# A change to a kernel

A Trainium2 kernel in Tile for eight cores. Each change is traced through the code before it is run; then its result is given, and at the end why.

## The inputs

From the reference program:

~~~python
D_MODEL = 1024
BATCH = 1
SEQ = 2048
DEPTH = 1
N_META = 16
BLOCK = 128
PAD = BLOCK - N_META
HEAD_DIM = 64
SB_HEADS = 8
SB_WIDTH = SB_HEADS * HEAD_DIM
SWA_Q_HEADS = 16
SWA_KV_HEADS = 2
SWA_GROUP = SWA_Q_HEADS // SWA_KV_HEADS
SWA_WIDTH = SWA_Q_HEADS * HEAD_DIM
SWA_KV_WIDTH = SWA_KV_HEADS * HEAD_DIM
WINDOW = 128
ROPE_THETA = 10000.0
RMS_EPS = 1e-6
SPLITS = (SB_WIDTH, SB_WIDTH, SB_WIDTH, SWA_WIDTH, SWA_KV_WIDTH, SWA_KV_WIDTH, SB_WIDTH, SWA_WIDTH, D_MODEL, D_MODEL)
IN_COLS = sum(SPLITS)
kernel_name = "hybrid_stickbreak_swa_sink_gated"
_drawn_inputs = setup_float32
def setup_float32(seed: int = 0) -> dict:
    key = jax.random.key(0)
    ks = jax.random.split(key, 10)
    f32 = jnp.float32
    x = jax.random.normal(ks[0], (BATCH, SEQ, D_MODEL), f32)
    meta_tokens = jax.random.normal(ks[1], (N_META, D_MODEL), f32)
    norm_gain = 1.0 + 0.02 * jax.random.normal(ks[2], (DEPTH, D_MODEL), f32)
    w_in = jax.random.normal(ks[3], (DEPTH, D_MODEL, IN_COLS), f32) * D_MODEL ** -0.5
    w_branch_sb = jax.random.normal(ks[4], (DEPTH, SB_WIDTH, D_MODEL), f32) * SB_WIDTH ** -0.5
    w_branch_swa = jax.random.normal(ks[5], (DEPTH, SWA_WIDTH, D_MODEL), f32) * SWA_WIDTH ** -0.5
    w_out = jax.random.normal(ks[6], (DEPTH, D_MODEL, D_MODEL), f32) * D_MODEL ** -0.5
    attn_sinks = jax.random.normal(ks[7], (DEPTH, SWA_Q_HEADS), f32)
    final_norm_gain = 1.0 + 0.02 * jax.random.normal(ks[8], (D_MODEL,), f32)
    return {"x": x, "meta_tokens": meta_tokens, "norm_gain": norm_gain, "w_in": w_in,
            "w_branch_sb": w_branch_sb, "w_branch_swa": w_branch_swa, "w_out": w_out,
            "attn_sinks": attn_sinks, "final_norm_gain": final_norm_gain}
def setup_float32(seed=0):
    import zlib
    import numpy as np
    out = dict(_drawn_inputs(seed))
    spreads = {}
    factors = {'meta_tokens': 4.942, 'norm_gain': 8.0, 'attn_sinks': 8.0, 'final_norm_gain': 3.0}
    for name, (base, spread) in spreads.items():
        noise = np.random.default_rng([zlib.crc32(name.encode()), seed]).standard_normal(out[name].shape)
        drawn = base * np.exp(spread * noise) if base else spread * noise
        out[name] = __import__('jax').numpy.asarray(drawn.astype(out[name].dtype))
    for name, factor in factors.items():
        out[name] = (out[name] * factor).astype(out[name].dtype)
    return out
def setup_inputs():
    return {k: jnp.asarray(v).astype(jnp.bfloat16) for k, v in setup_float32(0).items()}
~~~

## The kernel

This version passes the check below. Parts that the changes do not touch are left out, as marked.

~~~python
import numpy as np
import concourse.bass as bass
import concourse.tile as tile
from concourse import mybir
DT = mybir.dt
ALU = mybir.AluOpType
ACT = mybir.ActivationFunctionType
F32, BF16, F16 = DT.float32, DT.bfloat16, DT.float16
GROUPS = [list(range(8))]
NB = 16
T = 2176
PAD = 112
NEG = -1.0e30
O_SBQ, O_SBK, O_SBV, O_SWQ, O_SWK, O_SWV, O_SBZ, O_SWZ, O_GSB, O_GSW = (
    0, 512, 1024, 1536, 2560, 2688, 2816, 3328, 4352, 5376)
def input_shard_spec():
    return {"attn_sinks": (None, ("core_a", "core_b", "hbm"))}
def _tables():
    half = 32
    inv = 10000.0 ** (-np.arange(half, dtype=np.float64) / half)
    pos = np.arange(T, dtype=np.float64) - PAD
    ang = inv[:, None] * pos[None, :]
# ... lines 23 to 39 left out
_PRIO = dict(
# ... lines 41 to 116 left out
_PEN = 14
_ENG = dict(
# ... lines 119 to 154 left out
    at = {e: 0.0 for e in engines}
    at.update(X=0.0, ACT=1.1, DVE=1.6)
# ... lines 157 to 212 left out
def kernel(tc, ins, outs):
# ... lines 214 to 224 left out
    groups = [(14, 2), (12, 2), (10, 2), (8, 2), (6, 2), (4, 2), (2, 2), (0, 2)]
# ... lines 226 to 228 left out
    for q in qs:
        R = 128 // q
# ... lines 231 to 234 left out
    d_pack = nc.inline_tensor(np.concatenate(parts, 1), name="c_pack")
    pid = nc.sync.partition_id()
    from contextlib import ExitStack
    es = ExitStack()
    with es:
        cst = es.enter_context(tc.tile_pool(name="cst", bufs=1))
        big = es.enter_context(tc.tile_pool(name="big", bufs=1))
        wk = es.enter_context(tc.tile_pool(name="wk", bufs=2))
        sm = es.enter_context(tc.tile_pool(name="sm", bufs=4))
        psum = es.enter_context(tc.tile_pool(name="psum", bufs=1, space=bass.MemoryType.PSUM))
        bank_t = [psum.tile([128, 512], F32, name=f"bank{i}") for i in range(8)]
# ... lines 246 to 262 left out
        eg = es.enter_context(tc.tile_pool(name="eg", bufs=1))
        ecm = ExitStack()
        ea = ecm.enter_context(tc.tile_pool(name="ea", bufs=1))
        ew = ecm.enter_context(tc.tile_pool(name="ew", bufs=2))
        xrow = x[0].rearrange("(b r p) d -> p b r d", b=2, r=8)
        xs = [ea.tile([128, 1024], BF16, name=f"xs{i}") for i in range(3)]
        xnp = [ea.tile([128, 1024], F16, name=f"xn{i}") for i in range(3)]
        nc.sync.dma_start(out=xs[1][:, 0:512], in_=xrow[:, 0, bass.ds(pid, 1), 0:512])
        nc.sync.dma_start(out=xs[1][:, 512:1024], in_=xrow[:, 0, bass.ds(pid, 1), 512:1024])
        nc.sync.dma_start(out=xs[2][:], in_=xrow[:, 1, bass.ds(pid, 1), :])
        idp = cst.tile([128, 256], F16, name="idp")
        nc.gpsimd.dma_start(out=idp[:], in_=d_id[:, :])
        ident, perm = idp[:, 0:128], idp[:, 128:256]
        mhalf = cst.tile([128, 1], F32, name="mhalf")
        nc.gpsimd.memset(mhalf[:], -0.5)
        nc.vector.memset(xs[0][:], 0.0)
        gk = cst.tile([128, 8], BF16, name="gk")
        gkf = cst.tile([128, 8], F32, name="gkf")
# ... lines 281 to 283 left out
        wst = ea.tile([128, 8, 512], BF16, name="wst")
        wkst = ea.tile([128, 8, 256], BF16, name="wkst")
        csr = ea.tile([128, 3, 2, 128], F16, name="csr")
        xT = [ea.tile([128, 8, 128], F16, name=f"xT{i}") for i in range(3)]
        xg = [None, None]
        xg[0] = [eg.tile([128, 8, 512], F16, tag=f"eg{h}", name=f"xg0{h}") for h in range(2)]
        Wkv = ea.tile([128, 8, 256], F16, name="Wkv")
        KB = ea.tile([128, 2, 192], F16, name="KB")
        xg[1] = eg.tile([128, 8, 1024], F16, tag="eg2", name="xg1")
        W = ea.tile([128, 8, 512], F16, name="W")
        cs = ea.tile([128, 2, 2048], F16, name="cs")
        nc.sync.dma_start(out=gk[:], in_=ins["norm_gain"].rearrange("o (k p) -> p (o k)", p=128))
        nc.sync.dma_start(out=wst[:, :, 0:64], in_=wqkv[:, :, 0, bass.ds(pid * 64, 64)])
        nc.sync.dma_start(out=wst[:, :, 64:128], in_=wqkv[:, :, 1, bass.ds(pid * 64, 64)])
        nc.sync.dma_start(out=wst[:, :, 128:256], in_=wv[:, :, bass.ds(pid * 128 + O_SWQ, 128)])
        pack = cst.tile([128, int(offs[-1])], F32, name="pack")
        pk_ = [pack[:, int(offs[i]):int(offs[i + 1])] for i in range(len(parts))]
# ... lines 301 to 304 left out
        sink = cst.tile([128, 2], BF16, name="sink")
        nsink = cst.tile([128, 2], F32, name="nsink")
        smkb = [cst.tile([128, 2, 257], F32, name=f"smk{i}") for i in range(2)]
        gbq, fgq = {}, {}
        for q in qs:
            gbq[q] = cst.tile([128, 1024 // q], BF16, name=f"gbq{q}")
            fgq[q] = cst.tile([128, 1024 // q], BF16, name=f"fgq{q}")
        own = {}
        def after(dma, inst):
            tc.add_manual_dep(dma.ins, inst.ins.name, mybir.DependencyInfo(mybir.DependencyClass.Sync, mybir.DependencyReason.DATA), reason="load order")
        def nosync(inst, prev):
            tc.add_manual_dep(inst.ins, prev.ins.name, mybir.DependencyInfo(mybir.DependencyClass.NoSync, mybir.DependencyReason.DATA), reason="issue order")
            return inst
        sp_last = []
        def in_turn(d):
            nosync(d, sp_last[-1])
            sp_last.append(d)
        def later_loads(gate0):
            ds_ = [nc.sync.dma_start(out=wkst[:], in_=wv[:, :, O_SWK:O_SWK + 256]),
                   nc.sync.dma_start(out=csr[:, 1:3, :, :], in_=d_csr[128:, :, :].rearrange(
                       "(b r p) s c -> p b r (s c)", b=2, r=8)[:, :, bass.ds(pid, 1), :]),
                   nc.sync.dma_start(out=wst[:, :, 256:320], in_=wqkv[:, :, 2, bass.ds(pid * 64, 64)]),
                   nc.sync.dma_start(out=wst[:, :, 320:384], in_=wv[:, :, bass.ds(pid * 64 + O_SBZ, 64)]),
                   nc.sync.dma_start(out=wst[:, :, 384:512], in_=wv[:, :, bass.ds(pid * 128 + O_SWZ, 128)]),
                   nc.sync.dma_start(out=pack[:], in_=d_pack[:, :]),
                   nc.sync.dma_start(out=cs[:, :, 0:1024], in_=d_cst[:, :, 0:1024])]
            for d in ds_:
                after(d, gate0)
            return ds_[-2]
        XO = big.tile([128, 8, 256], BF16, name="XO")
        for lo, nb in groups:
            own[lo] = XO[:, lo // 2, :]
        def last_loads(gate1):
            for d in (nc.sync.dma_start(out=sink[:], in_=ins["attn_sinks"][0, :].partition_broadcast(128)),
                      nc.sync.dma_start(out=csr[:, 0, :, :], in_=d_csr[0:128, :, :])):
                after(d, gate1)
        def own_loads(gate2):
            ds_ = [nc.sync.dma_start(out=cs[:, :, 1024:2048], in_=d_cst[:, :, 1024:2048])]
            src = x[0].rearrange("(g r s) d -> r s g d", s=8, r=32)
            for jq in range(4):
                rs_, c_ = slice(jq * 32, jq * 32 + 32), slice(jq * 256, jq * 256 + 256)
                ds_.append(nc.sync.dma_start(out=XO[rs_, :, :], in_=src[:, bass.ds(pid, 1), :, c_].rearrange("r o g d -> r (o g) d")))
            for jq in range(4):
                rs_, c_ = slice(jq * 32, jq * 32 + 32), slice(jq * 256, jq * 256 + 256)
                ds_.append(nc.sync.dma_start(out=gbq[4][rs_, :], in_=ins["norm_gain"][0, c_].partition_broadcast(32)))
                ds_.append(nc.sync.dma_start(out=fgq[4][rs_, :], in_=ins["final_norm_gain"][c_].partition_broadcast(32)))
            for d in ds_:
                after(d, gate2)
            sp_last.append(ds_[-1])
        QT = big.tile([128, 2048], F16, name="QT")
        KT = big.tile([128, T], F16, name="KT")
        SQ = big.tile([128, 2, 2048], F16, name="SQ")
        V = big.tile([128, 17, 64], F16, name="V")
        SZ = big.tile([128, NB, 192], F16, name="SZ")
        OG = SZ[:].rearrange("p b c -> p (b c)").bitcast(BF16).rearrange("p (b c) -> p b c", b=NB)
        KVL = big.tile([128, 8, 2, 192], F16, name="KVL")
        KV0 = big.tile([128, 192], F16, name="KV0")
        HI, LO = 9 * 128, 8 * 128
        Ph = [big.tile([128, HI + 1], F32, name=f"Ph{i}") for i in range(2)]
        Pl = [big.tile([128, LO + 1], F32, name=f"Pl{i}") for i in range(2)]
        wh = [big.tile([128, HI], BF16, name=f"wh{i}") for i in range(2)]
        wl = [big.tile([128, LO], BF16, name=f"wl{i}") for i in range(2)]
        nc.vector.memset(KT[64:128, :], 0.0)
        nc.vector.memset(QT[64:128, :], 0.0)
        def rms_tail(ss_ap, n=1):
            ms = sm.tile([128, 4], F32, name="ms")
            nc.vector.tensor_scalar(ms[:, :n], ss_ap, 1.0 / 1024, 1e-6, ALU.mult, ALU.add)
            rs = sm.tile([128, 4], F32, name="rs")
            nc.gpsimd.tensor_tensor(rs[:, :n], ms[:, :n], mhalf[:].to_broadcast([128, n]), ALU.pow)
            return rs
        pst = {}
        def prep_a(i):
            xn = xnp[i]
            ss = sm.tile([128, 2], F32, name="hss", bufs=3)
            if i == 1:
                nc.scalar.activation(xn[:, 0:512], xs[i][:, 0:512], ACT.Square, accum_out=ss[:, 0:1])
                nc.vector.tensor_tensor_reduce(xn[:, 512:1024], xs[i][:, 512:1024], xs[i][:, 512:1024], 1.0, 1024e-6,
                                               ALU.mult, ALU.add, ss[:, 1:2])
            else:
                nc.scalar.activation(xn[:], xs[i][:], ACT.Square, accum_out=ss[:, 0:1])
            pst[i] = ss
        def prep_r(i):
            ss = pst[i]
            ms = sm.tile([128, 1], F32, name="hms", bufs=3)
            if i == 1:
                nc.vector.tensor_scalar(ms[:], ss[:, 0:1], ss[:, 1:2], 1.0 / 1024, ALU.add, ALU.mult)
            else:
                nc.vector.tensor_scalar(ms[:], ss[:, 0:1], 1.0 / 1024, 1e-6, ALU.mult, ALU.add)
            rs = pst[i] = sm.tile([128, 1], F32, name="hrs", bufs=3)
            nc.gpsimd.tensor_tensor(rs[:], ms[:], mhalf[:], ALU.pow)
        def prep_n(i, c0, c1, act=False):
            if act:
                nc.scalar.activation(xnp[i][:, c0:c1], xs[i][:, c0:c1], ACT.Copy, scale=pst[i][:, 0:1])
            else:
                nc.vector.tensor_scalar(xnp[i][:, c0:c1], xs[i][:, c0:c1], pst[i][:, 0:1], None, ALU.mult)
        def prep_c(i, k0=0, k1=8, act=False):
            pt = pbank([128, 8, 128], F16)
            for k in range(k0, k1):
                nc.tensor.transpose(pt[:, k, :], xnp[i][:, 128 * k:128 * (k + 1)], ident)
            if act:
                return nc.scalar.copy(xT[i][:, k0:k1, :], pt[:, k0:k1, :])
            return nc.vector.tensor_copy(xT[i][:, k0:k1, :], pt[:, k0:k1, :])
        def warm(n):
            wb = pbank([128, 256], F32)
            for _ in range(n):
                nc.tensor.matmul(wb, ident, idp[:], start=True, stop=True)
        hs = ExitStack()
        hc = hs.enter_context(tc.collective(replica_groups=GROUPS, shared_outs=[xg[0][0][:], xg[0][1][:], xg[1][:], KVL[:]], sems=4))
        def head_send(i, dst, src, pat):
            inc = hc.remote_dma_broadcast_einops(dst, src, remote_sem=hc.sems[i], **pat)
            hc.wait_inc(hc.sems[i], inc, acquire=[dst])
        def send_x0(h):
            head_send(h, xg[0][h][:], xT[1][:, 4 * h:4 * h + 4, :].rearrange("p k t -> p (k t)"), dict(repeat="R p c -> S p R c"))
        def send_x1():
            head_send(2, xg[1][:], xT[2][:].rearrange("p k t -> p (k t)"), dict(repeat="R p c -> S p R c"))
        def xgk(g, k):
            t, k = (xg[0][k // 4], k % 4) if g == 0 else (xg[1], k)
            return t[:, :, 128 * k:128 * k + 128]
        def fold(eng, dst, src, lo, hi):
            for k in range(8):
                if eng is nc.scalar:
                    eng.activation(dst[:, k, lo:hi], src[:, k, lo:hi], ACT.Copy, scale=gkf[:, k:k + 1])
                else:
                    eng.tensor_scalar(dst[:, k, lo:hi], src[:, k, lo:hi], gkf[:, k:k + 1], None, ALU.mult)
        KVS = ea.tile([128, 8, 2, 192], F16, tag="wkst", name="KVS")
        kst = {}
        def kv_a(i):
# ... lines 432 to 434 left out
            raw = ew.tile([128, 256], F16, name="rawk")
            nc.scalar.copy(raw[:], pk[:, :256])
            t1 = ew.tile([128, 128], F16, name="t1k")
            t2 = ew.tile([128, 128], F16, name="t2k")
# ... lines 439 to 442 left out
            kr = ew.tile([128, 2, 2, 64], F16, name="kr")
# ... lines 444 to 461 left out
        def kv(kb):
            if kb == 0:
                return KV0
            return KVL[:, (kb - 1) % 8, (kb - 1) // 8, :]
        tst = {}
        def t_mm(g, c, w0):
            pa = pbank([128, 512], F32)
            for k in range(8):
                nc.tensor.matmul(pa[:], W[:, k, w0:w0 + 128], xgk(g, k)[:, 4 * c:4 * c + 4, :],
                                 start=k == 0, stop=k == 7)
            return pa
        hp = {}
        def t_part(c, w0, h):
            if h == 0:
                hp[c, w0] = pbank([128, 512], F32)
            for k in range(4 * h, 4 * h + 4):
                nc.tensor.matmul(hp[c, w0], W[:, k, w0:w0 + 128], xgk(0, k)[:, 4 * c:4 * c + 4, :],
                                 start=k == 0, stop=k == 7)
        def proj_qk(g, c):
            c0 = 1024 * g + 512 * c
            pa = hp[c, 0]
            nc.scalar.copy(QT[0:64, c0:c0 + 512], pa[0:64, :])
            nc.vector.tensor_copy(KT[0:64, 128 + c0:640 + c0], pa[64:128, :])
        def proj_sq(g, c):
            pb = hp[c, 128]
            raw = ew.tile([128, 512], F16, name="raw")
            nc.scalar.copy(raw[:], pb[:])
            tst[g, c] = raw
        def proj_rope(g, c):
            c0 = 1024 * g + 512 * c
            sl = slice(c0, c0 + 512)
            raw = tst[g, c]
            pr = pbank([128, 512], F32)
            nc.tensor.matmul(pr[:], perm, raw[:], start=True, stop=True)
            t1 = ew.tile([128, 512], F16, name="t1")
            nc.vector.tensor_tensor(t1[:], raw[:], cs[:, 0, sl], ALU.mult)
            t2 = ew.tile([128, 512], F16, name="t2")
            nc.vector.tensor_tensor(t2[:], pr[:], cs[:, 1, sl], ALU.mult)
            nc.vector.tensor_tensor(SQ[0:64, 0, sl], t1[0:64, :], t2[0:64, :], ALU.add)
            nc.vector.tensor_tensor(SQ[64:128, 1, sl], t1[64:128, :], t2[64:128, :], ALU.add)
        def proj_r(g, r):
            b = 8 * g + r
            pa = pbank([128, 2, 256], F32)
            for i in range(2):
                for k in range(8):
                    nc.tensor.matmul(pa[:, i, :], xgk(g, k)[:, r + i, :], W[:, k, 256:512],
                                     start=k == 0, stop=k == 7)
            sg = ew.tile([128, 2, 192], F32, name="sg")
            nc.scalar.activation(sg[:], pa[:, :, 64:256], ACT.Tanh, scale=0.5)
            nc.vector.tensor_copy(V[:, b + 1:b + 3, :], pa[:, :, 0:64])
            nc.vector.scalar_tensor_tensor(SZ[:, b:b + 2, :], sg[:], 1.0, pa[:, :, 64:256], ALU.add, ALU.mult)
        def proj_meta():
            pa = pbank([128, 512], F32)
            for k in range(8):
                nc.tensor.matmul(pa[:, :128], W[:, k, 0:128], xT[0][:, k, :], start=k == 0, stop=k == 7)
            for k in range(8):
                nc.tensor.matmul(pa[:, 128:192], xT[0][:, k, :], W[:, k, 256:320], start=k == 0, stop=k == 7)
            nc.vector.tensor_copy(KT[0:64, 0:128], pa[64:128, :128])
            nc.vector.tensor_copy(V[:, 0, :], pa[:, 128:192])
        ng = len(groups)
        dims = {lo: (8 // nb, 128 * nb, 16 * nb) for lo, nb in groups}
        def half(t, k, lo):
            q, N, RW = dims[lo]
            n = N // 128
            return t[:, k % n, (k // n) * RW:(k // n) * RW + RW]
        sst = {}
        def sw_scores(b):
# ... lines 529 to 540 left out
        def sw_max(bs):
            nmx = sm.tile([128, 2, 2], F32, name="nmx", bufs=16)
            for i, b in enumerate(bs):
                smk = smkb[slot_of["smk", b]]
                mask = msw if b else msw0
                for h in range(2):
                    nc.vector.tensor_tensor_reduce(smk[:, h, 0:256], sst[b]["sc"][:, 256 * h:256 * h + 256], mask, -0.125,
                                                   nsink[:, h:h + 1], ALU.add, ALU.min, nmx[:, i, h:h + 1])
                sst[b]["smk"] = smk
            sst[bs] = nmx
        def sw_exp(bs):
            nmx = sst[bs]
            den = sm.tile([128, 2, 2], F32, name="den", bufs=16)
            for i, b in enumerate(bs):
                pe = wk.tile([128, 2, 258], BF16, name="pe", bufs=3)
                for h in range(2):
                    nc.scalar.activation(pe[:, h, 0:257], sst[b]["smk"][:, h, :], ACT.Exp, bias=nmx[:, i, h:h + 1],
                                         scale=-1.0, accum_out=den[:, i, h:h + 1])
                sst[b]["pe"] = pe
            sst[bs] = (den,)
        def sw_trans(b):
            st = sst[b]
            pt = pbank([128, 8, 128], BF16)
            for q in range(4):
                nc.tensor.transpose(pt[:, q, :], st["pe"][:, q // 2, 128 * (q % 2):128 * (q % 2) + 128], identb)
            pT = wk.tile([128, 4, 128], BF16, name="pT", bufs=3)
            nc.vector.tensor_copy(pT[:], pt[:, 0:4, :])
            st["pT"] = pT
        def sw_pv(bs):
            po = pbank([128, 4, 128], F32)
            for i, b in enumerate(bs):
                for h in range(2):
                    for s in range(2):
                        nc.tensor.matmul(po[:, i, 64 * h:64 * h + 64], sst[b]["pT"][:, 2 * h + s, :], kv(b + s)[:, 128:192],
                                         start=s == 0, stop=s == 1)
            sst[bs] = sst[bs] + (po,)
        def sw_inv(bs):
            (den,) = sst[bs]
            rd = sm.tile([128, 2, 2], F32, name="rd", bufs=16)
            nc.vector.reciprocal(rd[:, :len(bs)], den[:, :len(bs)])
            sst[bs] = (rd,)
        def sw_out(bs):
            rd, po = sst[bs]
            for i, b in enumerate(bs):
                for h in range(2):
                    c = slice(64 + 64 * h, 128 + 64 * h)
                    nc.vector.scalar_tensor_tensor(OG[:, b, c], po[:, i, 64 * h:64 * h + 64], rd[:, i, h:h + 1], SZ[:, b, c],
                                                   ALU.mult, ALU.mult)
        bst = {}
        def segs(b):
            nk = b + 2
            n_hi = (nk + 1) // 2
            i_ = bst[b]["i"]
            return ((nk - n_hi, nk, Ph[i_], wh[i_], HI), (0, nk - n_hi, Pl[i_], wl[i_], LO))
        def sb_z(b, i_):
            bst[b] = {"i": i_}
            nk = b + 2
            for k0, k1, P, w, ext in segs(b):
                off = ext - 128 * (k1 - k0)
                f0 = PAD if k0 == 0 else 0
                for c in range(k0, k1, 4):
                    lo = max(PAD, 128 * c)
                    hi = min(128 * (c + 4), 128 * k1)
                    z = pbank([128, 512], F32)
                    last = hi == 128 * nk
                    nc.tensor.matmul(z[:, :hi - lo], QT[:, 128 * b:128 * b + 128], KT[:, lo:hi], start=True, stop=not last)
                    if last:
                        nc.tensor.matmul(z[:, hi - lo - 128:hi - lo], identb, msb, start=False, stop=True)
                    p0 = off + lo - 128 * k0
                    nc.scalar.activation(P[:, p0:p0 + hi - lo], z[:, :hi - lo], ACT.Sigmoid, scale=-0.125)
        def sb_scan(b):
            prev = None
            for k0, k1, P, w, ext in segs(b):
                off = ext - 128 * (k1 - k0)
                f0 = PAD if k0 == 0 else 0
                if prev is not None:
                    nc.vector.tensor_copy(P[:, ext:ext + 1], prev)
                rev = P[:, off + f0:ext][:, ::-1]
                nc.vector.tensor_tensor_scan(rev, rev, rev, 1.0 if prev is None else prev, ALU.mult, ALU.bypass)
                prev = P[:, off:off + 1]
        def sb_sub(b):
            for k0, k1, P, w, ext in segs(b):
                off = ext - 128 * (k1 - k0)
                f0 = PAD if k0 == 0 else 0
                nc.gpsimd.tensor_tensor(w[:, f0:128 * (k1 - k0)], P[:, off + f0 + 1:ext + 1], P[:, off + f0:ext], ALU.subtract)
        def sb_trans(b):
            wT = wk.tile([128, 17, 128], BF16, name="wT")
            bst[b]["wT"] = wT
            for k0, k1, P, w, ext in segs(b):
                for c in range(k0, k1, 5):
                    n = min(5, k1 - c)
                    pt = pbank([128, 8, 128], BF16)
                    for q in range(n):
                        nc.tensor.transpose(pt[:, q, :], w[:, 128 * (c - k0 + q):128 * (c - k0 + q + 1)], identb)
                    nc.scalar.copy(wT[:, c:c + n, :], pt[:, :n, :])
        def sb_out(b):
            nk = b + 2
            wT = bst[b]["wT"]
            po = pbank([128, 4, 128], F32)
            for q in reversed(range(nk)):
                nc.tensor.matmul(po[:, 0, 0:64], wT[:, q, :], V[:, q, :], start=q == nk - 1, stop=q == 0)
            nc.vector.scalar_tensor_tensor(OG[:, b, 0:64], po[:, 0, 0:64], 0.5, SZ[:, b, 0:64], ALU.mult, ALU.mult)
        def bcast(dst, src, stream, **kw):
            with tc.collective(replica_groups=GROUPS, shared_outs=[dst], sems=1, stream=stream) as cc:
                (recv,) = cc.sems
                inc = cc.remote_dma_broadcast_einops(dst, src, remote_sem=recv, **kw)
                cc.wait_inc(recv, inc, acquire=[dst])
        nc.gpsimd.memset(SQ[64:128, 0, :], 0.0)
        prep_a(1)
# ... lines 650 to 692 left out
        def op(name, alt, fn, deps=(), acq=(), rel=(), table=None, prio=0.0):
            if isinstance(alt[0], str):
                alt = [alt]
            kind = {"pp": "zp", "z": "zp"}
            acq = [a for k in acq for a in ([(kind.get(k[0], k[0]), k[1]), ("ps", k[1])] if k[0] in ("pp", "pt", "z", "po") else [k])]
            rel = [a for k in rel for a in ([(kind.get(k[0], k[0]), k[1]), ("ps", k[1])] if k[0] in ("pp", "pt", "z", "po") else [k])]
            ops[name] = dict(alt=alt, fn=fn, deps=list(deps), acq=acq, rel=rel, table=table, prio=prio, eng=None)
        def evac(n):
            return [("ACT", 0.833e-3 * n + 0.06), ("DVE", 0.52e-3 * n + 0.08)]
        def evac32(n):
            return [("ACT", 0.833e-3 * n + 0.06), ("DVE", 1.05e-3 * n + 0.07)]
        T_ = {}
        C = 0.53e-3
        def copy(e, dst, src):
            if e == "ACT":
                nc.scalar.copy(dst, src)
            else:
                nc.vector.tensor_copy(dst, src)
        op("kvl", ("X", 5.0), None)
        op("xg1", ("X", 2.3), None)
# ... lines 713 to 716 left out
        def meta1(e):
            pa = T_["meta"] = pbank([128, 512], F32)
            for k in range(8):
                nc.tensor.matmul(pa[:, :128], W[:, k, 0:128], xT[0][:, k, :], start=k == 0, stop=k == 7)
            for k in range(8):
                nc.tensor.matmul(pa[:, 128:192], xT[0][:, k, :], W[:, k, 256:320], start=k == 0, stop=k == 7)
        op("meta", ("PE", 0.85), meta1, acq=[("pp", "meta")])
        def meta2(e):
            nc.vector.tensor_copy(KT[0:64, 0:128], T_["meta"][64:128, :128])
            nc.vector.tensor_copy(V[:, 0, :], T_["meta"][:, 128:192])
        op("meta_e", ("DVE", 0.35), meta2, ["meta"], rel=[("pp", "meta")])
        def m0(e):
            pk = T_["k0"] = pbank([128, 512], F32)
            for k in range(8):
                nc.tensor.matmul(pk[:, :256], xT[0][:, k, :], Wkv[:, k, :], start=k == 0, stop=k == 7)
        op("k0", ("PE", 1.1), m0, acq=[("pp", "k0")])
        def m1(e):
            raw = T_["k0r"] = ew.tile([128, 256], F16, name="rawk")
            nc.scalar.copy(raw[:], T_["k0"][:, :256])
        op("k0r", ("ACT", 0.27), m1, ["k0"], rel=[("pp", "k0")])
        def m2(e):
            raw = T_["k0r"]
            t1 = ew.tile([128, 128], F16, name="t1k")
            t2 = ew.tile([128, 128], F16, name="t2k")
# ... lines 741 to 744 left out
            kr = T_["k0k"] = ew.tile([128, 2, 2, 64], F16, name="kr")
# ... lines 746 to 750 left out
        def m3(e):
            pt = T_["k0t"] = pbank([128, 8, 128], F16)
            for g in range(2):
                nc.tensor.transpose(pt[:, g, :], T_["k0k"][:, g, :, :].rearrange("p d c -> p (d c)"), ident)
        op("k0t", ("PE", 0.14), m3, ["k0x"], acq=[("pt", "k0t")])
        def m4(e):
            copy(e, KB[:, :, 0:128], T_["k0t"][:, 0:2, :])
            in_turn(nc.sync.dma_start(out=KV0[:], in_=KB[:, bass.ds(pid // 4, 1), :]))
        op("k0e", evac(256), m4, ["k0t"], rel=[("pt", "k0t")])
        op("kv0", ("X", 3.0), None, ["k0e"])
        def proj_ops(g, c, done_q, done_s):
            i = (g, c)
            def qk(e):
                T_["qk", i] = t_mm(g, c, 0)
            c0 = 1024 * g + 512 * c
            if not done_q:
                op(f"qk{g}{c}", ("PE", 4096 * C), qk, ["xg1"] if g else [], acq=[("pp", f"qk{g}{c}")])
                op(f"Q{g}{c}", evac32(512), lambda e: copy(e, QT[0:64, c0:c0 + 512], T_["qk", i][0:64, :]),
                   [f"qk{g}{c}"], rel=[("pp", f"qk{g}{c}")])
                op(f"K{g}{c}", evac32(512), lambda e: copy(e, KT[0:64, 128 + c0:640 + c0], T_["qk", i][64:128, :]),
                   [f"qk{g}{c}"], rel=[("pp", f"qk{g}{c}")])
            else:
                op(f"Q{g}{c}", ("X", 0.0), None)
                op(f"K{g}{c}", ("X", 0.0), None)
            if not done_s:
                def sq(e):
                    T_["sq", i] = t_mm(g, c, 128)
                op(f"sq{g}{c}", ("PE", 4096 * C), sq, ["xg1"] if g else [], acq=[("pp", f"sq{g}{c}")])
                def rw(e):
                    raw = tst[g, c] = ew.tile([128, 512], F16, name="raw")
                    copy(e, raw[:], T_["sq", i][:])
# ... lines 782 to 784 left out
            def rp(e):
                T_["rp", i] = pbank([128, 512], F32)
                nc.tensor.matmul(T_["rp", i][:], perm, tst[g, c][:], start=True, stop=True)
            op(f"rp{g}{c}", ("PE", 0.28), rp, [f"rw{g}{c}"], acq=[("pp", f"rp{g}{c}")])
            sl = slice(c0, c0 + 512)
            def rx(e):
                t2 = T_["t2", i] = ew.tile([128, 512], F16, name="t2")
                nc.vector.tensor_tensor(t2[:], T_["rp", i][:], cs[:, 1, sl], ALU.mult)
            def rt(e):
                t1 = T_["t1", i] = ew.tile([128, 512], F16, name="t1")
                (nc.vector if e == "DVE" else nc.gpsimd).tensor_tensor(t1[:], tst[g, c][:], cs[:, 0, sl], ALU.mult)
            def ra(e):
                t1, t2 = T_["t1", i], T_["t2", i]
                en = nc.vector if e == "DVE" else nc.gpsimd
                en.tensor_tensor(SQ[0:64, 0, sl], t1[0:64, :], t2[0:64, :], ALU.add)
                en.tensor_tensor(SQ[64:128, 1, sl], t1[64:128, :], t2[64:128, :], ALU.add)
# ... lines 801 to 803 left out
        def projr_ops(g, r):
            b = 8 * g + r
            def mm(e):
                pa = T_["R", b] = pbank([128, 2, 256], F32)
                for i in range(2):
                    for k in range(8):
                        nc.tensor.matmul(pa[:, i, :], xgk(g, k)[:, r + i, :], W[:, k, 256:512],
                                         start=k == 0, stop=k == 7)
            op(f"R{b}", ("PE", 4096 * C), mm, ["xg1"] if g else [], acq=[("pp", f"R{b}")])
            def th(e):
                sg = T_["sg", b] = ew.tile([128, 2, 192], F32, name="sg")
                nc.scalar.activation(sg[:], T_["R", b][:, :, 64:256], ACT.Tanh, scale=0.5)
# ... lines 816 to 834 left out
        def sb_ops(b, sl_):
# ... lines 836 to 838 left out
            for s, k0, k1, ext in (("h", nk - n_hi, nk, HI), ("l", 0, nk - n_hi, LO)):
# ... lines 840 to 842 left out
                for ci, c in enumerate(range(k0, k1, 4)):
                    lo = max(PAD, 128 * c)
                    hi = min(128 * (c + 4), 128 * k1)
                    last = hi == 128 * nk
                    nm = f"z{b}{s}{ci}"
                    def mm(e, lo=lo, hi=hi, last=last, nm=nm):
                        z = T_[nm] = pbank([128, 512], F32)
                        nc.tensor.matmul(z[:, :hi - lo], QT[:, 128 * b:128 * b + 128], KT[:, lo:hi], start=True, stop=not last)
                        if last:
                            nc.tensor.matmul(z[:, hi - lo - 128:hi - lo], identb, msb, start=False, stop=True)
                    deps = {f"Q{b // 8}{b // 4 % 2}"}
# ... lines 854 to 858 left out
                    elif s == "l":
                        deps.add(f"z{b}h0")
                    op(nm, ("PE", (hi - lo + (128 if last else 0)) * C), mm, sorted(deps), acq)
                    p0 = off + lo - 128 * k0
                    def sg(e, lo=lo, hi=hi, nm=nm, p0=p0, s=s):
                        P = (Ph if s == "h" else Pl)[sl_["P" + s, b]]
                        nc.scalar.activation(P[:, p0:p0 + hi - lo], T_[nm][:, :hi - lo], ACT.Sigmoid, scale=-0.125)
                    op("g" + nm, ("ACT", 0.833e-3 * (hi - lo) + 0.06), sg, [nm], rel=[("z", nm)], table="sig")
                    sigs.append("g" + nm)
                def sc(e, s=s, ext=ext, off=off, f0=f0):
                    P = (Ph if s == "h" else Pl)[sl_["P" + s, b]]
                    prev = None
                    if s == "l":
                        prev = Ph[sl_["Ph", b]][:, HI - 128 * n_hi:HI - 128 * n_hi + 1]
                        nc.vector.tensor_copy(P[:, ext:ext + 1], prev)
                    rev = P[:, off + f0:ext][:, ::-1]
                    nc.vector.tensor_tensor_scan(rev, rev, rev, 1.0 if prev is None else prev, ALU.mult, ALU.bypass)
# ... lines 876 to 878 left out
                def su(e, s=s, ext=ext, off=off, f0=f0, n=128 * (k1 - k0)):
                    P = (Ph if s == "h" else Pl)[sl_["P" + s, b]]
                    w = (wh if s == "h" else wl)[sl_["w" + s, b]]
                    (nc.vector if e == "DVE" else nc.gpsimd).tensor_tensor(w[:, f0:n], P[:, off + f0 + 1:ext + 1], P[:, off + f0:ext], ALU.subtract)
                op(f"u{b}{s}", [("POOL", 2.17e-3 * n_ + 0.1), ("DVE", 1.05e-3 * n_ + 0.08)], su, [f"s{b}{s}"], acq=[("w" + s, b)], rel=[("P" + s, b)])
                for c in range(k0, k1, 5):
                    n = min(5, k1 - c)
                    nm = f"t{b}{s}{c}"
                    def tr(e, s=s, c=c, n=n, k0=k0, nm=nm):
                        if ("wT", b) not in T_:
                            T_["wT", b] = wk.tile([128, 17, 128], BF16, name="wT")
                        pt = T_[nm] = pbank([128, 8, 128], BF16)
                        w = (wh if s == "h" else wl)[sl_["w" + s, b]]
                        for q in range(n):
                            nc.tensor.transpose(pt[:, q, :], w[:, 128 * (c - k0 + q):128 * (c - k0 + q + 1)], identb)
                    first = s == "h" and c == k0
                    op(nm, ("PE", 0.077 * n), tr, [f"u{b}{s}"] + ([] if first else [f"t{b}h{nk - n_hi}"]),
                       [("pt", nm)] + ([("wT", b)] if first else []), [("w" + s, b)])
# ... lines 897 to 899 left out
            def pv(e):
                po = T_["po", b] = pbank([128, 4, 128], F32)
                for q in reversed(range(nk)):
                    nc.tensor.matmul(po[:, 0, 0:64], T_["wT", b][:, q, :], V[:, q, :], start=q == nk - 1, stop=q == 0)
# ... lines 904 to 907 left out
        def sw_ops(b):
            def sc(e):
                sst[b] = {}
                sw_scores(b)
# ... lines 912 to 914 left out
            def tr(e):
                pt = T_["pt", b] = pbank([128, 8, 128], BF16)
                for q in range(4):
                    nc.tensor.transpose(pt[:, q, :], sst[b]["pe"][:, q // 2, 128 * (q % 2):128 * (q % 2) + 128], identb)
            op(f"r{b}", ("PE", 0.27), tr, [f"p{b}"], [("pt", f"r{b}")], [("pe", b)])
            def cp(e):
                sst[b]["pT"] = wk.tile([128, 4, 128], BF16, name="pT", bufs=3)
                copy(e, sst[b]["pT"][:], T_["pt", b][:, 0:4, :])
# ... lines 923 to 930 left out
        def oa(e):
            ss = T_["oss"] = sm.tile([128, 8], F32, name="ss4")
            for i in range(8):
                xn = ew.tile([128, 512], F16, tag=f"xno{i % 2}", name="xno")
                nc.scalar.activation(xn[:, 0:256], XO[:, i, :], ACT.Square, accum_out=ss[:, i:i + 1])
        op("xo", ("X", 9.0), None)
        op("oa", ("ACT", 3.2), oa, ["xo"], [("xno", "oa0"), ("xno", "oa1")], [("xno", "oa0"), ("xno", "oa1")])
        def ob(e):
            pq = T_["opq"] = pbank([128, 4, 128], F32)
            nc.tensor.matmul(pq[:, 0, 0:8], eq[4], T_["oss"][:], start=True, stop=True)
        op("ob", ("PE", 0.25), ob, ["oa"], [("po", "own")])
        def oc(e):
            ms = T_["oms"] = sm.tile([128, 8], F32, name="oms")
            nc.vector.tensor_scalar(ms[:, :ng], T_["opq"][:, 0, 0:ng], 1.0 / 1024, 1e-6, ALU.mult, ALU.add)
        op("oc", ("DVE", 0.07), oc, ["ob"], rel=[("po", "own")])
        def od(e):
            rs = own["rs"] = sm.tile([128, 8], F32, name="ors")
            nc.gpsimd.tensor_tensor(rs[:, :ng], T_["oms"][:, :ng], mhalf[:].to_broadcast([128, ng]), ALU.pow)
        op("od", ("POOL", 1.65), od, ["oc"])
        for i in range(4):
            def oe(e, i=i):
                xn = T_["oxn", i] = ew.tile([128, 512], F16, tag=f"xno{i % 2}", name="xno")
                for u in range(2):
                    g_ = 2 * i + u
                    if e == "ACT":
                        nc.scalar.activation(xn[:, 256 * u:256 * u + 256], XO[:, g_, :], ACT.Copy, scale=own["rs"][:, g_:g_ + 1])
                    else:
                        nc.vector.tensor_scalar(xn[:, 256 * u:256 * u + 256], XO[:, g_, :], own["rs"][:, g_:g_ + 1], None, ALU.mult)
            op(f"oe{i}", [("ACT", 0.8), ("DVE", 0.4)], oe, ["od"], [("xno", f"oe{i}")])
            def oh(e, i=i):
                v = T_["oxn", i][:].rearrange("p (u n) -> p u n", u=2)
                (nc.vector if e == "DVE" else nc.gpsimd).tensor_tensor(v, v, gbq[4][:].unsqueeze(1).to_broadcast([128, 2, 256]), ALU.mult)
            op(f"oh{i}", [("DVE", 0.35), ("POOL", 1.12)], oh, [f"oe{i}", "gq"])
            def of(e, i=i):
                pt = T_["opt", i] = pbank([128, 8, 128], F16)
                for c in range(4):
                    nc.tensor.transpose(pt[:, c, :], T_["oxn", i][:, 128 * c:128 * c + 128], ident)
            op(f"of{i}", ("PE", 0.27), of, [f"oh{i}"], [("pt", f"of{i}")], [("xno", f"oe{i}")])
            def og(e, i=i):
                xnT = T_["xnT", i] = big.tile([128, 4, 128], F16, name=f"xnT{i}")
                copy(e, xnT[:], T_["opt", i][:, 0:4, :])
# ... lines 972 to 974 left out
        def open_late(e):
            ecm.close()
            late = es.enter_context(tc.tile_pool(name="late", bufs=1, reuse_waits="tile"))
            lt2 = es.enter_context(tc.tile_pool(name="lt2", bufs=3, reuse_waits="tile"))
            late_open.extend([late, lt2])
            wt["Ws"] = late.tile([128, 8, 1024], BF16, name="Ws")
            wt["Wo"] = late.tile([128, 8, 1024], BF16, name="Wo")
            wt["Wb"] = late.tile([128, 4, 1024], BF16, name="Wb")
            in_turn(nc.sync.dma_start(out=wt["Ws"][:], in_=ins["w_branch_swa"][0].rearrange("(k p) c -> p k c", p=128)))
            in_turn(nc.sync.dma_start(out=wt["Wb"][:], in_=ins["w_branch_sb"][0].rearrange("(k p) c -> p k c", p=128)))
            in_turn(nc.sync.dma_start(out=wt["Wo"][:], in_=ins["w_out"][0].rearrange("(k p) c -> p k c", p=128)))
        last_early = ["k0e", "S00", "S01", "S10", "S11"] + [f"SZ{b}" for b in range(0, 16, 2)] + [f"V{b}" for b in range(0, 16, 2)] + [f"og{i}" for i in range(4)]
        op("late", ("X", 0.0), open_late, last_early)
# ... lines 988 to 992 left out
        def load_g0(e):
            wt["Wg0"] = [eg.tile([128, 8, 512], BF16, tag=f"eg{h}", name=f"Wg0{h}") for h in range(2)]
            for h in range(2):
                in_turn(nc.sync.dma_start(out=wt["Wg0"][h][:], in_=wv[:, :, O_GSB + 512 * h:O_GSB + 512 * h + 512]))
            for i in range(4):
                G = big.tile([128, 2, 2, 256], BF16, name=f"G{i}")
                T_["Gp", i] = G
                for u in range(2):
                    T_["Gt", 4 * i + 2 * u] = G[:, :, u, :]
        def load_g1(e):
            w1 = eg.tile([128, 8, 1024], BF16, tag="eg2", name="Wg1")
            wt["Wg1"] = [w1[:, :, 512 * h:512 * h + 512] for h in range(2)]
            in_turn(nc.sync.dma_start(out=w1[:], in_=wv[:, :, O_GSW:O_GSW + 1024]))
        op("lg0", ("X", 0.0), load_g0, ["R0", "R2", "R4", "R6"])
        op("Wg0d", ("DMA", 6.0), None, ["lg0"])
# ... lines 1008 to 1011 left out
        for w_ in range(2):
            for i in range(4):
                def gm(e, w_=w_, i=i):
                    pg = T_["G", w_, i] = pbank([128, 2, 256], F32)
                    for u in range(2):
                        for k in range(8):
                            for jq in range(4):
                                nc.tensor.matmul(pg[jq * 32:jq * 32 + 32, u, :], T_["xnT", i][:, 2 * u + k % 2, (k // 2) * 32:(k // 2) * 32 + 32],
                                                 wt[f"Wg{w_}"][jq // 2][:, k, 256 * (jq % 2):256 * (jq % 2) + 256],
                                                 start=k == 0, stop=k == 7)
                op(f"g{w_}{4 * i}", ("PE", 2.15), gm, [f"Wg{w_}", f"og{i}"], [("pp", f"g{w_}{i}")])
# ... lines 1023 to 1026 left out
        def fin_ops(i, lo, nb):
            q, NQ, RW = dims[lo]
            sc_ = NQ / 512
            nt = NQ // 128
            def ex(e):
                ROs[lo] = RO = late_open[1].tile([RW, 8, 192], BF16, name="RO")[:]
                bcast(RO, OG[:, lo:lo + nb, :], "x", rearrange="R (a S) b c -> S (b a) R c")
# ... lines 1034 to 1036 left out
            def f0b(e):
                pt = T_["f0", lo] = pbank([128, 12, RW], BF16)
                for c in range(8):
                    nc.tensor.transpose(pt[:, 4 + c, :], ROs[lo][:, c, 64:192], identb[0:RW, 0:RW])
                for c in range(8):
                    nc.tensor.transpose(pt[c % 2 * 64:c % 2 * 64 + 64, c // 2, :], ROs[lo][:, c, 0:64], identb[0:RW, 0:RW])
            op(f"f0b{lo}", ("PE", 0.5), f0b, [f"A{lo}"], [("pt", f"f0{lo}")], [("RO", lo)])
            def f0c(e):
                T_["ROT", lo] = late_open[1].tile([128, 12, RW], BF16, name="ROT")[:]
                copy(e, T_["ROT", lo], T_["f0", lo])
            op(f"f0c{lo}", evac(12 * RW), f0c, [f"f0b{lo}"], [("ROT", lo)], rel=[("pt", f"f0{lo}")])
            for nm, Wn, k0, nk, gi in (("M2", "Ws", 4, 8, 1), ("M", "Wb", 0, 4, 0)):
                def ym(e, nm=nm, Wn=Wn, k0=k0, nk=nk):
                    py = T_["y", nm, lo] = pbank([128, NQ], F32)
                    for k in range(nk):
                        for jq in range(q):
                            nc.tensor.matmul(py[jq * RW:jq * RW + RW, :], T_["ROT", lo][:, k0 + k, :], wt[Wn][:, k, jq * NQ:jq * NQ + NQ],
                                             start=k == 0, stop=k == nk - 1)
                op(f"y{nm}{lo}", ("PE", 0.31 * nk * sc_), ym, [f"f0c{lo}", Wn], [("pp", f"y{nm}{lo}")], [("ROT", lo)])
                def ys(e, nm=nm, gi=gi):
                    dst = T_[nm, lo] = late_open[0].tile([128, NQ], BF16, name=nm, bufs=3)[:]
                    nc.vector.scalar_tensor_tensor(dst, T_["Gt", lo][:, gi, :], 1.0, T_["y", nm, lo][:], ALU.add, ALU.mult)
                op(f"v{nm}{lo}", ("DVE", 0.08 + 0.54 * sc_), ys, [f"y{nm}{lo}", f"G{gi}{lo // 4 * 4}"], [(nm, lo)], [("pp", f"y{nm}{lo}")])
            def va(e):
                (nc.vector if e == "DVE" else nc.gpsimd).tensor_tensor(T_["M", lo], T_["M", lo], T_["M2", lo], ALU.add)
            op(f"va{lo}", [("DVE", 0.21), ("POOL", 0.6)], va, [f"vM{lo}", f"vM2{lo}"])
            def f2a(e):
                pt = T_["f2", lo] = pbank([128, 4, 128], BF16)
                for c in range(nt):
                    nc.tensor.transpose(pt[:, c, :], T_["M", lo][:, 128 * c:128 * c + 128], identb)
            op(f"f2a{lo}", ("PE", 0.08 * nt), f2a, [f"va{lo}"], [("pt", f"f2{lo}")], [("M", lo)])
            def f2b(e):
                T_["MT", lo] = late_open[1].tile([128, nt, 128], BF16, name="MT")
                copy(e, T_["MT", lo][:, :nt, :], T_["f2", lo][:, :nt, :])
            op(f"f2b{lo}", evac(128 * nt), f2b, [f"f2a{lo}"], [("MT", lo)], [("pt", f"f2{lo}")])
            def f2c(e):
                py = T_["h", lo] = pbank([128, NQ], F32)
                for k in range(8):
                    for jq in range(q):
                        nc.tensor.matmul(py[jq * RW:jq * RW + RW, :], half(T_["MT", lo], k, lo), wt["Wo"][:, k, jq * NQ:jq * NQ + NQ],
                                         start=k == 0, stop=k == 7)
            op(f"f2c{lo}", ("PE", 2.15 * sc_), f2c, [f"f2b{lo}", "Wo"], [("pp", f"h{lo}")], [("MT", lo)])
            def f2d(e):
                H = T_["H", lo] = late_open[1].tile([128, NQ], F32, name="H")[:]
                nc.vector.scalar_tensor_tensor(H, T_["h", lo][:], 0.5, own[lo], ALU.mult, ALU.add)
            op(f"f2d{lo}", ("DVE", 0.08 + 0.54 * sc_), f2d, [f"f2c{lo}"], [("H", lo)], [("pp", f"h{lo}")])
            def f2e(e):
                ss = T_["ss", lo] = sm.tile([128, 1], F32, name="ss")
                if e == "ACT":
                    nc.scalar.activation(T_["M2", lo], T_["H", lo], ACT.Square, accum_out=ss[:])
                else:
                    nc.vector.tensor_tensor_reduce(T_["M2", lo], T_["H", lo], T_["H", lo], 1.0, 0.0, ALU.mult, ALU.add, ss[:])
            op(f"f2e{lo}", [("ACT", 0.19 + 0.43 * sc_), ("DVE", 0.4)], f2e, [f"f2d{lo}"], rel=[("M2", lo)])
            def f3a(e):
                pq = T_["pq", lo] = pbank([128, 4, 128], F32)
                nc.tensor.matmul(pq[:, 0, 0:1], eq[q], T_["ss", lo][:], start=True, stop=True)
            op(f"f3a{lo}", ("PE", 0.2), f3a, [f"f2e{lo}"], [("po", f"f{lo}")])
            def f3b(e):
                ms = T_["ms", lo] = sm.tile([128, 4], F32, name="ms")
                nc.vector.tensor_scalar(ms[:, :1], T_["pq", lo][:, 0, 0:1], 1.0 / 1024, 1e-6, ALU.mult, ALU.add)
            op(f"f3b{lo}", ("DVE", 0.07), f3b, [f"f3a{lo}"], rel=[("po", f"f{lo}")])
            def f3c(e):
                rs = T_["rs", lo] = sm.tile([128, 4], F32, name="rs")
                nc.gpsimd.tensor_tensor(rs[:, :1], T_["ms", lo][:, :1], mhalf[:], ALU.pow)
            op(f"f3c{lo}", ("POOL", 0.55), f3c, [f"f3b{lo}"])
            def f3d(e):
                FO = T_["FO", lo] = late_open[1].tile([128, NQ], BF16, name="FO")
                nc.vector.scalar_tensor_tensor(FO[:, :NQ], T_["H", lo], T_["rs", lo][:, 0:1], fgq[q][:], ALU.mult, ALU.mult)
            op(f"f3d{lo}", ("DVE", 0.1 + 0.6 * sc_), f3d, [f"f3c{lo}"], [("FO", lo)], [("H", lo)])
            nu = NQ // 256
            for h in range(nu):
                def ag(e, h=h):
                    ALL = late_open[1].tile([128, 8, 256], BF16, name="ALL")
                    bcast(ALL[:], T_["FO", lo][:, 256 * h:256 * h + 256], next(turn), repeat="R p c -> S p R c")
                    dst = out[0, 128 * lo:128 * (lo + nb), :].rearrange("(r s) d -> r s d", s=8)
                    for jq in range(q):
                        c0 = jq * NQ + 256 * h
                        queue = nc.scalar if lo == T_["last"] and jq % 2 else nc.sync
                        queue.dma_start(out=dst[:, :, c0:c0 + 256], in_=ALL[jq * RW:jq * RW + RW, :, :])
                op(f"ag{h}_{lo}", ("POOL", 0.8), ag, [f"f3d{lo}"], [("ALL", (lo, h))])
                op(f"agd{h}_{lo}", ("DMA", 1.5), None, [f"ag{h}_{lo}"])
                op(f"agx{h}_{lo}", ("X", 1.8), None, [f"agd{h}_{lo}"], rel=[("FO", lo)])
                op(f"outd{h}_{lo}", ("DMA", 1.65), None, [f"agx{h}_{lo}"])
                op(f"out{h}_{lo}", ("X", 2.0), None, [f"outd{h}_{lo}"], rel=[("ALL", (lo, h))])
        for i, (lo, nb) in enumerate(groups):
            fin_ops(i, lo, nb)
        pools = dict(ps=8, zp=5, pt=2, po=2, Ph=2, Pl=2, wh=2, wl=2, wT=2, smk=2, pe=3, pT=3, raw=2, t1=2, t2=2, sg=2, xno=2,
                     M=3, M2=3, ROT=3, MT=3, H=3, FO=3, ALL=3, RO=3)
        ops["R0"]["alt"] = [("X", 0.0)]
        r0_bank = banks["next"] = 4
        ops["R0"]["fn"]("PE")
        ops["R0"]["fn"] = None
        kv_b(1)
        kv_b(2)
        proj_rope(0, 0)
        head_send(3, KVL[:].rearrange("p r b c -> p r (b c)"), KVS[:].rearrange("p r b c -> p r (b c)"),
                  dict(rearrange="R p S c -> S p R c"))
        own_loads(nc.gpsimd.memset(Ph[1][:, HI:HI + 1], 1.0))
        hs.close()
        nc.gpsimd.tensor_scalar(nsink[:], sink[:], -1.0, None, ALU.mult)
        for i in range(2):
            nc.gpsimd.tensor_copy(smkb[i][:, :, 256], nsink[:])
        prep_c(0, 0, 8)
        for n, o in ops.items():
            o["prio"] += _PRIO.get(n, 0.0)
            o["eng"] = _ENG.get(n)
        order_, held, _ = _plan(ops, pools, 0.2, _PEN)
        slot_of.update(held)
        T_["last"] = [lo for _, n, _, _ in order_ for lo, _ in groups if n == f"f3d{lo}"][-1]
        bank_of = {held["ps", "R0"]: r0_bank}
        for _, n, _, _ in order_:
            for k in ops[n]["acq"]:
                if k[0] == "ps" and held[k] not in bank_of:
                    while banks["next"] in bank_of.values():
                        banks["next"] = (banks["next"] + 1) % 8
                    bank_of[held[k]] = banks["next"]
        for _, n, e, _ in order_:
            if ops[n]["fn"]:
                banks["cur"] = next((bank_of[held[k]] for k in ops[n]["acq"] if k[0] == "ps"), None)
                ops[n]["fn"](e)
~~~

## The check

Each version is built for the chip and then run in the instruction-level simulator with its race detector on. The run must end, and the outputs must be finite and agree with the reference within bounds. A version can fail by a data race, a semaphore race, a deadlock, NaN or inf, wrong values, a read of memory that it has not written, or a refusal by the build. The simulator fills memory that was never written with NaN and refuses most reads of bytes that still belong to an earlier tile. Tile gives a tile its slot at its first write; tiles of one tag take their slots in the order in which the code first writes them, while other ready work may be reordered; a deadlock over slots is found when the kernel is built.

## Change 1, to the kernel above

~~~diff
--- before.py
+++ after.py
@@ -1111,8 +1111,7 @@
                     dst = out[0, 128 * lo:128 * (lo + nb), :].rearrange("(r s) d -> r s d", s=8)
                     for jq in range(q):
                         c0 = jq * NQ + 256 * h
-                        queue = nc.scalar if lo == T_["last"] and jq % 2 else nc.sync
-                        queue.dma_start(out=dst[:, :, c0:c0 + 256], in_=ALL[jq * RW:jq * RW + RW, :, :])
+                        nc.sync.dma_start(out=dst[:, :, c0:c0 + 256], in_=ALL[jq * RW:jq * RW + RW, :, :])
                 op(f"ag{h}_{lo}", ("POOL", 0.8), ag, [f"f3d{lo}"], [("ALL", (lo, h))])
                 op(f"agd{h}_{lo}", ("DMA", 1.5), None, [f"ag{h}_{lo}"])
                 op(f"agx{h}_{lo}", ("X", 1.8), None, [f"agd{h}_{lo}"], rel=[("FO", lo)])
@@ -1142,7 +1141,6 @@
             o["eng"] = _ENG.get(n)
         order_, held, _ = _plan(ops, pools, 0.2, _PEN)
         slot_of.update(held)
-        T_["last"] = [lo for _, n, _, _ in order_ for lo, _ in groups if n == f"f3d{lo}"][-1]
         bank_of = {held["ps", "R0"]: r0_bank}
         for _, n, _, _ in order_:
             for k in ops[n]["acq"]:
~~~

### Trace

1. Hunk 1, in `ag` inside `fin_ops`: the output stores of the group whose `f3d` comes last in the plan went half to the ACT queue (odd `jq`) and half to SP; now all go to SP. Touched: tile `ALL` (tag ALL, three slots), DRAM `out`, and the DMA semaphores of the two queues. Hunk 2 removes the assignment `T_["last"] = [...]`. No shape, index, pool, PSUM bank or explicit semaphore changes.

2. Names. Who reads `T_["last"]`? In the printed code only the removed line `queue = nc.scalar if lo == T_["last"] and jq % 2 else nc.sync` reads it. `T_` is otherwise keyed by tuples and by names such as "meta", "k0", "oss", "opq" and "oms". Could a left-out line of `fin_ops` read it? Those lines (1034 to 1036) are not shown, and nothing printed points to such a read. The local `queue` is used only in the removed call. `order_` is still used by the bank loop and by the emission loop.

3. Coverage of the stores. `dims[lo] = (8 // nb, 128 * nb, 16 * nb)` with nb = 2 gives q = 4, NQ = 256, RW = 32, so nu = 1 and h = 0. For jq = 0: c0 = 0, partitions 0:32. For jq = 1: c0 = 256, partitions 32:64. For jq = 3: c0 = 768, partitions 96:128. `dst` is 256 rows as (r=32, s=8, d), sliced to 32 x 8 x 256; the source is 32 x 8 x 256. Shapes agree, and all four column ranges are written once. Over the eight values of lo, rows 0 to 2047 are covered, as before.

4. Legality. The SP store is plain, BF16 to the output, with no cast visible in the changed line; seven of the eight groups already issue exactly this call from `nc.sync`, and jq 0 and 2 of the last group as well. The Trainium skill's DMA page puts plain copies on SP or ACT alike as HWDGE, with a limit of 65,535 descriptors per engine. Each store has 32 x 8 = 256 runs of 512 bytes, far below that limit.

5. Does a store read `ALL` before the broadcast has arrived? `bcast` has `cc.wait_inc(recv, inc, acquire=[dst])` on `ALL[:]` ahead of the stores. Tile records the acquire as the access that the stores depend on, and it makes the semaphores for whichever engine issues. Moving jq 1 and 3 to SP removes the need for ACT to wait and leaves SP the wait it already has for jq 0 and 2. Nothing relied on ACT having waited, since each read carries its own dependency.

6. Two stores in flight on one queue: does an order matter? The DMA page states that completion is not FIFO per issuing engine. The four stores read disjoint partitions and write disjoint columns of `out`, so any completion order gives the same bytes. Other groups write other rows.

7. Slot reuse of `ALL`. Three slots; a fourth `ALL` tile must await the four stores of one of the three before it. Tile's release depends on all accessors, whichever queue they use. For the last group by `f3d`, could another `ALL` follow? `ag` follows `f3d` for each group, and `_plan` is partly left out, so the exact place of the last group's `ag` is unseen. Either way the release counts four SP stores in place of two on each queue.

8. Semaphores. Does sharing give a wait that different increments can meet? The skill warns that two DMAs in flight on one semaphore can satisfy each other's count. Before the change jq 0 and 2 of the last group, and all four of each earlier group, were already together in flight from SP, with Tile assigning the HW-DMA semaphores (eight logical DMA-HW processors). The new case for the last group is four SP stores, the same pattern as groups that remain unchanged. Final completion is taken by the kernel-tail drain, which covers those processors.

9. Deadlock. SP now waits for the last broadcast and then issues four stores. Does anything that this broadcast needs sit behind them on SP? `bcast` is prepared from `FO`, made on DVE; weight loads through `in_turn` on SP feed `Ws`, `Wb`, `Wo` and the gates, which the last group's `f3d` already needed. The first SP store of that group sat in the same place with the same wait, so the added two extend it without a new cycle. `in_turn` is not applied to output stores, so no NoSync edge of `in_turn` changes. ACT loses two instructions; no printed dependency names them.

10. Does the plan shift? `_plan(ops, pools, 0.2, _PEN)` runs with the same ops, as `ag` is only a closure and its `op` line is unchanged. Banks and held slots thus stay identical; `T_["last"]` was computed after the plan and fed nothing but the queue choice.

11. Weighing. No fault found. The riskiest new access is the SP read of `ALL[32:64]` and `ALL[96:128]` of the last group; `cc.wait_inc(recv, inc, acquire=[dst])` with Tile's dependency tracking closes it. The change should cost only some issue time at the tail. Forecast: it passes.

Verdict before the run: it passes the check (chance of passing: 96 in 100).

### Result

The version passed the check.

## Why change 1 passed

A near version read memory that it had not written, or went out of bounds:

~~~text
concourse.bass_interp.WorkerFailure: Worker process crashed during simulation: 1 (exit code 1), 2 (exit code 1), 3 (exit code 1), 4 (exit code 1), 6 (exit code 1), 8 (exit code 1)
Worker 1 raised ValueError: ALL_2384: access pattern [[65536, 4], [256, 256], [1, 256]] at element offset 0, with 2-byte elements, spans bytes [0, 131072) of each partition, counted from the tensor's first byte there, but the tensor's bytes there are [0, 4096). On trn2 a run past the end does not wrap into the next partition: it lands on whatever is allocated after the tensor in the same one. Keep the access inside the tensor, or allocate one tensor that covers the whole range
[cut]
~~~

From that version to this one:

~~~diff
--- before.py
+++ after.py
@@ -1110,5 +1110,7 @@
                     bcast(ALL[:], T_["FO", lo][:, 256 * h:256 * h + 256], next(turn), repeat="R p c -> S p R c")
                     dst = out[0, 128 * lo:128 * (lo + nb), :].rearrange("(r s) d -> r s d", s=8)
-                    nc.sync.dma_start(out=dst.rearrange("r s (j c) -> j r s c", j=q), in_=ALL[:].rearrange("(j r) s c -> j r s c", j=q))
+                    for jq in range(q):
+                        c0 = jq * NQ + 256 * h
+                        nc.sync.dma_start(out=dst[:, :, c0:c0 + 256], in_=ALL[jq * RW:jq * RW + RW, :, :])
                 op(f"ag{h}_{lo}", ("POOL", 0.8), ag, [f"f3d{lo}"], [("ALL", (lo, h))])
                 op(f"agd{h}_{lo}", ("DMA", 1.5), None, [f"ag{h}_{lo}"])
~~~

The stores still read `ALL` only after the broadcast has landed. `cc.wait_inc(recv, inc, acquire=[dst])` holds no engine. It makes this core's later reads of `ALL` wait for the count, whichever queue issues them, so moving the odd `jq` stores from `nc.scalar` to `nc.sync` loses no wait.

The easiest place to break is how the partitions are addressed. The loop keeps one store per `jq`, `in_=ALL[jq * RW:jq * RW + RW, :, :]`, with partitions in dim 0 (32 of them from 0, 32, 64 and 96) and columns `c0 = jq * 256` in `out`. The near version folded the four stores into one, with `ALL[:].rearrange("(j r) s c -> j r s c", j=q)`. The message prints the pattern [[65536, 4], [256, 256], [1, 256]]: dim 0 is j, and r and s have merged into 256 steps of 256 elements. That is 256 * 256 * 2 = 131072 bytes in a partition where the tensor has 4096. The message says that such a run does not wrap into the next partition, and the skill's DMA page agrees that the partition comes from dim 0 alone.

The removed `T_["last"]` had its only printed reader in the removed `queue` line.

The trace in hindsight. The forecast was right. Steps 3 and 5 decided it: coverage with dim-0 slices (32 x 8 x 256 each, four column ranges, eight groups) and the acquire on `ALL`. Step 3 checked shapes but did not name the dim-0 rule that the near version broke. Step 5 speaks of SP's wait; the declared acquire is what makes each reader wait. Step 2 rested on unseen lines of `fin_ops` for other readers of `T_["last"]`; the pass shows that none needed it. Step 7 left the last group's exact place in the plan open; the pass settles that no slot or queue deadlock arises in the build and simulation. Chip timing: not run.

To carry over. When stores from an SBUF tile are moved or merged, check that each access pattern takes its partitions from dim 0 alone and that every issuing queue's read falls under the acquire of the buffer; a change of queue by itself alters neither.
